# A change to a kernel

A Trainium2 kernel in Tile. Each change is traced through the code before it is run; then its result is given, and at the end why.

## The inputs

From the reference program:

~~~python
D_MODEL = 2048
BATCH = 1
SEQ = 256
DEPTH = 1
CHUNK = 64
SB_HEADS = 8
SB_HEAD_DIM = 128
SB_WIDTH = SB_HEADS * SB_HEAD_DIM
Q_BLOCK = 128
SGU_GROUPS = 8
SGU_GROUP_DIM = 128
SGU_WIDTH = SGU_GROUPS * SGU_GROUP_DIM
SGU_BLOCK = 128
N_BRANCHES = 2
IN_COLS = 3 * SB_WIDTH + 2 * SGU_WIDTH + N_BRANCHES * D_MODEL
N_GROUPS = 4
EXPERTS_PER_GROUP = 8
N_EXPERTS = N_GROUPS * EXPERTS_PER_GROUP
TOP_K_INNER = 2
D_EXPERT = 512
EXPERT_BLOCK = 128
LN_EPS = 1e-5
DEEPNORM_ALPHA = (2.0 * DEPTH) ** 0.25
DEEPNORM_BETA = (8.0 * DEPTH) ** -0.25
kernel_name = "chunk_causal_hybrid_sb_sgu_hmoe_deepnorm"
_drawn_inputs = setup_inputs
def setup_inputs(seed: int = 0) -> dict:
    key = jax.random.key(seed)
    ks = jax.random.split(key, 24)
    f32 = jnp.float32
    d = D_MODEL
    def nrm(k, shape, scale):
        return jax.random.normal(k, shape, f32) * scale
    return {
        "x": nrm(ks[0], (BATCH, SEQ, d), 1.0),
        "c": nrm(ks[1], (BATCH, d), 1.0),
        "w_ada": nrm(ks[2], (DEPTH, d, 6 * d), d ** -0.5),
        "b_ada": nrm(ks[3], (DEPTH, 6 * d), 0.01),
        "w_in": nrm(ks[4], (DEPTH, d, IN_COLS), d ** -0.5),
        "sgu_w": nrm(ks[5], (DEPTH, SGU_GROUPS, SGU_BLOCK, SGU_BLOCK), 0.5 * SGU_BLOCK ** -0.5),
        "sgu_b": 1.0 + nrm(ks[6], (DEPTH, SGU_GROUPS, SGU_BLOCK), 0.02),
        "sgu_ln_g": 1.0 + nrm(ks[7], (DEPTH, SGU_WIDTH), 0.02),
        "sgu_ln_b": nrm(ks[8], (DEPTH, SGU_WIDTH), 0.02),
        "w_proj_a": nrm(ks[9], (DEPTH, SB_WIDTH, d), SB_WIDTH ** -0.5),
        "w_proj_b": nrm(ks[10], (DEPTH, SGU_WIDTH, d), SGU_WIDTH ** -0.5),
        "w_out": nrm(ks[11], (DEPTH, d, d), DEEPNORM_BETA * d ** -0.5),
        "ln1_g": 1.0 + nrm(ks[12], (DEPTH, d), 0.02),
        "ln1_b": nrm(ks[13], (DEPTH, d), 0.02),
        "w_group": nrm(ks[14], (DEPTH, d, N_GROUPS), d ** -0.5),
        "b_group": nrm(ks[15], (DEPTH, N_GROUPS), 0.01),
        "w_router": nrm(ks[16], (DEPTH, d, N_EXPERTS), d ** -0.5),
        "b_router": nrm(ks[17], (DEPTH, N_EXPERTS), 0.01),
        "w_gate": nrm(ks[18], (DEPTH, N_EXPERTS, d, D_EXPERT), d ** -0.5),
        "w_up": nrm(ks[19], (DEPTH, N_EXPERTS, d, D_EXPERT), d ** -0.5),
        "w_down": nrm(ks[20], (DEPTH, N_EXPERTS, D_EXPERT, d), DEEPNORM_BETA * D_EXPERT ** -0.5),
        "ln2_g": 1.0 + nrm(ks[21], (DEPTH, d), 0.02),
        "ln2_b": nrm(ks[22], (DEPTH, d), 0.02),
    }
def setup_inputs(seed=0):
    import zlib
    import numpy as np
    out = dict(_drawn_inputs(seed))
    spreads = {}
    factors = {'b_ada': 4.654,
     'sgu_b': 8.0,
     'sgu_ln_g': 36.078,
     'sgu_ln_b': 36.112,
     'b_group': 64.0,
     'b_router': 19.984,
     'ln2_g': 7.489,
     'ln2_b': 7.803}
    for name, (base, spread) in spreads.items():
        noise = np.random.default_rng([zlib.crc32(name.encode()), seed]).standard_normal(out[name].shape)
        drawn = base * np.exp(spread * noise) if base else spread * noise
        out[name] = __import__('jax').numpy.asarray(drawn.astype(out[name].dtype))
    for name, factor in factors.items():
        out[name] = (out[name] * factor).astype(out[name].dtype)
    return out
~~~

## The kernel

This version passes the check below. Parts that the changes do not touch are left out, as marked.

~~~python
import math
from contextlib import ExitStack
import concourse.bass as bass
import concourse.tile as tile
from concourse import mybir
from concourse._compat import with_exitstack
F32 = mybir.dt.float32
F32R = mybir.dt.float32r
I32 = mybir.dt.int32
AF = mybir.ActivationFunctionType
ALU = mybir.AluOpType
AX = mybir.AxisListType
D = 2048
KT = 16
NT = 2
T = 256
H = 8
G = 8
NE = 32
EPS = 1e-5
ALPHA = 2.0 ** 0.25
FAR = 1000.0
NST = 4
NW = 6
NM8 = 8
NMORE = 2
ADA3 = (2, 1, 0, 0, 1, 1, 0, 1, 1, 1)
ADAM = (1, 1, 1, 1, 1, 1, 1, 1, 2, 1, 1, 1, 1, 1, 1, 1)
ADAO = (1, 1, 1, 1)
# ... lines 30 to 33 left out
HEADA = (1,) * 8
SLOTS = 512 + 64
WIDE = range(2, 26, 4)
@with_exitstack
def trunk_kernel(ctx, tc, x, c_t, w_ada1, w_ada2, b_ada, b_adac, w_in, sgu_wt, sgu_b, sgu_ln, w_pr, w_o, w_r, b_r,
                 w_gu, w_down, ln1_c, ln1_g, ln1_b, ln2_g, ln2_b, out):
    nc = tc.nc
    E = mybir.EngineType
    ctx.enter_context(tc.manual_schedule(engines={E.SP, E.Pool}))
    cp = ctx.enter_context(tc.tile_pool(name="consts", bufs=1))
    wk = ctx.enter_context(tc.tile_pool(name="work", bufs=1))
    ps = ctx.enter_context(tc.tile_pool(name="psum", bufs=1, space=bass.MemoryType.PSUM))
    V, S, P, TE = nc.vector, nc.scalar, nc.gpsimd, nc.tensor
    def m8(name, dt=F32):
        return wk.tile([128, D], dt, name=name, tag="m8", bufs=NM8)
    def w8(name, dt=F32):
        return wk.tile([128, D], dt, name=name, tag="w", bufs=NW)
    def k4(name, dt=F32):
        return wk.tile([128, 1024], dt, name=name, tag="k4", bufs=1)
    def k2(name, dt=F32):
        return wk.tile([128, 512], dt, name=name, tag="k2", bufs=4)
    def k1(name, dt=F32):
        return wk.tile([128, 256], dt, name=name, tag="k1", bufs=5)
    def pa(name):
        return ps.tile([128, 512], F32, name=name, tag="pa", bufs=4)
    def pb(name):
        return ps.tile([128, 512], F32, name=name, tag="pb", bufs=4)
    def blocks(t, n=4):
        return [t[:, 512 * i:512 * (i + 1)] for i in range(n)]
    def row_bcast(v):
        return bass.AP(tensor=v.tensor, offset=v.offset, ap=[[0, 128], [1, D]])
    ring = [cp.tile([128, D], F32, name=f"ring{i}") for i in range(NST)]
    at = [0]
    def chunk(src, cond=None):
        t = ring[at[0] % len(ring)]
        at[0] += 1
        dst = t if len(src.shape) == 2 else t.rearrange("p (a b) -> p a b", a=src.shape[1])
        if cond is None:
            nc.sync.dma_start(dst, src)
        else:
            nc.sync.dma_start(dst, src, cond=cond)
        return t
    nT = [m8(f"nT{i}") for i in range(2)]
    X = [m8(f"x{n}") for n in range(NT)]
    vt, sut, qT, kT_ = m8("vt"), m8("sut"), m8("qT"), m8("kT")
    l1c = sut[:, :2 * KT].rearrange("p (a k) -> p a k", a=2)
    cact = cp.tile([128, KT], F32, name="cact")
    S.dma_start(cact, c_t)
    S.dma_start(l1c, ln1_c)
    bcol = cp.tile([128, 6 * KT], F32, name="bcol")
    brc = cp.tile([36, 1], F32, name="brc")
    lnc = cp.tile([128, 2, G], F32, name="lnc")
    wr = cp.tile([128, KT, 39], F32, name="wr")
    ones = cp.tile([128, 128], F32, name="ones")
    V.memset(ones, 1.0)
    V.memset(wr[:, :, 38:39], 1.0)
    before = cp.tile([128, 128], F32, name="before")
    P.affine_select(before, ones, [[1, 128]], ALU.is_gt, 0.0, base=0, channel_multiplier=-1)
    notbefore = cp.tile([128, 128], F32, name="notbefore")
    V.tensor_scalar(notbefore, before, -1.0, 1.0, op0=ALU.mult, op1=ALU.add)
    ident = cp.tile([128, 128], F32, name="ident")
    P.affine_select(ident, ones, [[1, 128]], ALU.is_equal, 0.0, base=0, channel_multiplier=-1)
    quart = cp.tile([128, 1], F32, name="quart")
# ... lines 97 to 99 left out
    eps = cp.tile([128, 1], F32, name="eps")
    V.memset(eps, EPS)
    desc = cp.tile([128, 8], F32, name="desc")
    P.iota(desc, pattern=[[-1, 8]], base=8, channel_multiplier=0, allow_small_or_imprecise_dtypes=True)
    slotc = cp.tile([128, 11], F32, name="slotc")
# ... lines 105 to 113 left out
    place = cp.tile([32, NE], F32, name="place")
    V.memset(place[:, 0:1], NE - 1.0)
    for c0, c1, st, base, by in ((1, 2, 1, 6, 1), (2, 26, 4, 0, 1), (3, 27, 4, 7, 3), (4, 27, 4, 8, 3), (5, 27, 4, 9, 3),
                                 (26, 32, 1, 25, 1)):
        P.iota(place[:, c0:c1:st], pattern=[[by, (c1 - c0 + st - 1) // st]], base=base, channel_multiplier=0,
               allow_small_or_imprecise_dtypes=True)
    erow = cp.tile([32, NE], F32, name="erow")
    P.iota(erow, pattern=[[1, NE]], base=0, channel_multiplier=0, allow_small_or_imprecise_dtypes=True)
    ecol = cp.tile([32, 2], F32, name="ecol")
    P.iota(ecol, pattern=[[0, 2]], base=0, channel_multiplier=1, allow_small_or_imprecise_dtypes=True)
    V.memset(erow[:, 0:1], 1e6)
    V.memset(ecol[0:1, 1:2], 1e6)
    csg = cp.tile([128, KT], F32, name="csg")
    S.activation(csg, cact, AF.Silu)
    def stats(parts, name):
        st = wk.tile([128, 4, 6], F32, name=f"st_{name}", tag="st", bufs=4)
        for i, p in enumerate(parts):
            V.bn_stats(st[:, i], p)
        return moments(st, len(parts), name)
    def moments(st, n, name):
        mv = wk.tile([128, 4], F32, name=f"mv_{name}", tag="mv", bufs=4)
        V.bn_aggr(mv[:, 0:2], st[:, :n])
        S.activation(mv[:, 3:4], mv[:, 1:2], AF.Sqrt, bias=eps)
        V.reciprocal(mv[:, 2:3], mv[:, 3:4])
        return mv
    def norm_x():
        means = []
        for n in range(NT):
            mv = stats(blocks(X[n]), f"x{n}")
            V.tensor_scalar(X[n][:, :256], X[n][:, :256], mv[:, 0:1], mv[:, 2:3], op0=ALU.subtract, op1=ALU.mult)
            means.append(mv)
        for n in range(NT):
            mv = means[n]
            V.tensor_scalar(X[n][:, 256:], X[n][:, 256:], mv[:, 0:1], mv[:, 2:3], op0=ALU.subtract, op1=ALU.mult)
    def run_idle(to, n):
        for i in range(n):
            TE.matmul(to[:, :128], ones, ones, start=True, stop=True)
    def turn_x(kp):
        pt = pb(f"pt{kp}")
        for k in range(2):
            for n in range(NT):
                TE.transpose(pt[:, k * 256 + n * 128:k * 256 + (n + 1) * 128],
                             X[n][:, (2 * kp + k) * 128:(2 * kp + k + 1) * 128], ident)
        S.copy(nT[kp // 4][:, (kp % 4) * 512:(kp % 4 + 1) * 512], pt)
    def split(w):
        wh, wl = w8("wh", F32R), w8("wl", F32R)
        S.copy(wh, w)
        V.tensor_sub(wl, w, wh)
        return wh, wl
    def split_out(dh, dl, src):
        S.copy(dh, src)
        V.tensor_sub(dl, src, dh)
    def mm3(acc, lh, ll, rh, rl, first, last):
        TE.matmul(acc, lh, rh, start=first, stop=False)
        TE.matmul(acc, lh, rl, start=False, stop=False)
        TE.matmul(acc, ll, rh, start=False, stop=last)
    big = wk.tile([128, KT * SLOTS], F32R, name="hT", tag="big", bufs=1)
    hh, hl = big[:, :2 * D], big[:, 2 * D:4 * D]
    def hT(part, kt, c0=0, c1=256):
        return part[:, kt * 256 + c0:kt * 256 + c1]
    w_at = [0]
    early = []
    def in_chunk():
        i = w_at[0]
        w_at[0] += 1
        return split(early.pop(0) if early else chunk(w_in[i]))
    def row_part(accs, parts, kts, w, c0, first, last, begins=False):
        wh, wl = parts
        if begins:
# ... lines 183 to 188 left out
        for k, kt in enumerate(kts):
# ... lines 190 to 193 left out
    def col_part(accs, parts, kts, w, c0):
        wh, wl = parts
        for t in range(4):
            for k, kt in enumerate(kts):
                s = slice(k * w + c0 + t * 128, k * w + c0 + (t + 1) * 128)
                mm3(accs[t // 2][:, (t % 2) * 256:(t % 2 + 1) * 256], wh[:, s], wl[:, s], hT(hh, kt), hT(hl, kt),
                    k == 0, kt == kts[-1])
    def col_tile(name, parts=None):
        wh, wl = parts or in_chunk()
        acc = pa(name)[:, :256]
        for kt in range(KT):
            s = slice(kt * 128, (kt + 1) * 128)
            mm3(acc, wh[:, s], wl[:, s], hT(hh, kt), hT(hl, kt), kt == 0, kt == KT - 1)
        return acc
    cols = {n: cp.tile([128, KT], F32, name=n) for n in ("sh1", "sc1", "sh2", "sc2")}
    held = {}
    def ada_part(v, src, k0, wd, on_pe=False):
        on_pe = on_pe or v == 1
        pg = pb(f"pg{v}")
        comp = k2(f"comp{v}")[:, :wd]
        for i, a in enumerate(src):
            w = a if any(a is t for t in held.values()) else chunk(a)
            for k in range(D // wd):
                kt = D // wd * i + k
                col, ws = csg[:, kt:kt + 1], w[:, wd * k:wd * (k + 1)]
                if on_pe:
                    j = kt % 4
                    TE.matmul(pg[32 * j:32 * j + 32, :wd], col.to_broadcast([128, 32]), ws, start=kt < 4, stop=kt >= 12)
                elif kt == 0:
                    V.tensor_scalar(comp, ws, col, None, op0=ALU.mult)
# ... lines 224 to 228 left out
        if on_pe:
            S.copy(comp, pg[:, :wd])
        if held:
            yield
        if on_pe:
            pg = pb("pcols")
        for b in range(nb):
            TE.matmul(pg[:, b:b + 1], comp[:, b * 128:(b + 1) * 128], quart if on_pe else ones[:, 0:1],
                      start=True, stop=True)
        V.scalar_tensor_tensor(cols["sc1" if v == 1 else "sh1"][:, k0:k0 + nb], pg[:, 0:nb], float(v == 1),
                               bcol[:, v * KT + k0:v * KT + k0 + nb], op0=ALU.add, op1=ALU.add)
        yield
    def ada_half(f):
        for v in range(2):
            yield from ada_part(v, [w_ada1[v, 0, 2 * f + c] for c in range(2)], 2 * f, 256, True)
    def ada_stage(s):
        for v in range(2):
            yield from ada_part(v, [w_ada1[v, s, c] for c in range(4)], 4 * s, 512, s == 1)
    vtv = vt.rearrange("p (n c) -> p n c", n=NT)
    sva = [[pa(f"sv{g}{n}") for n in range(NT)] for g in range(2)]
    def park(dst, acc, first):
        if first:
            S.copy(dst, acc)
        else:
            V.tensor_add(dst, dst, acc)
    def in_stage(kts):
# ... lines 255 to 261 left out
        for kt in kts:
            t = nT[kt // 8][:, (kt % 8) * 256:(kt % 8 + 1) * 256]
            V.tensor_scalar(t, t, cols["sc1"][:, kt:kt + 1], cols["sh1"][:, kt:kt + 1], op0=ALU.mult, op1=ALU.add)
            split_out(hT(hh, kt), hT(hl, kt), t)
            if first and kt == 0:
                S.copy(wh[:, 1024:], w0[:, 1024:])
        V.tensor_sub(wl, w0, wh)
        coming, left = (wh, wl), 10 * 512 // w
        for dst in (None, sut, qT, kT_, vtv):
            for g in range(2):
                c0 = g * 512 % w
                if c0 == 0:
                    parts, left = coming, left - 1
                    coming = in_chunk() if left else None
                if dst is None:
                    row_part(sva[g], parts, kts, w, c0, first, last, first and g == 0)
                else:
                    accs = [pb(f"a{g}{n}") for n in range(2)]
                    if dst is vtv:
                        row_part(accs, parts, kts, w, c0, True, True)
                    else:
                        col_part(accs, parts, kts, w, c0)
                    for n in range(2):
                        park(dst[:, n, g * 512:(g + 1) * 512] if dst is vtv else
                             dst[:, (2 * g + n) * 512:(2 * g + n + 1) * 512], accs[n], first)
                yield
    gate1, gate2 = [None], [None]
    def ada_steps():
        for v in (2, 3, 4, 5):
# ... lines 291 to 294 left out
            for h in range(2):
                acc = k4(f"acc{v}")
                for a in range(8):
                    w = chunk(w_ada2[v - 2, h, a])
                    for k in range(2):
                        c, ws = csg[:, 2 * a + k:2 * a + k + 1], w[:, 1024 * k:1024 * (k + 1)]
                        if a == 0 and k == 0:
                            V.tensor_scalar(acc, ws, c, None, op0=ALU.mult)
                        else:
                            V.scalar_tensor_tensor(acc, ws, c, acc, op0=ALU.mult, op1=ALU.add)
                    yield
                pg = pb(f"pg{v}")
                if v in (2, 5):
                    for i in range(2):
                        j = 2 * h + i
                        TE.matmul(pg[32 * j:32 * j + 32, :], ones[:, :32], acc[:, 512 * i:512 * (i + 1)],
                                  start=True, stop=True)
                    V.tensor_add(comp[64 * h:64 * h + 64], comp[64 * h:64 * h + 64], pg[64 * h:64 * h + 64])
                    if h == 1:
                        (gate1 if v == 2 else gate2)[0] = comp
                else:
                    for b in range(8):
                        TE.matmul(pg[:, b:b + 1], acc[:, 128 * b:128 * (b + 1)], ones[:, 0:1], start=True, stop=True)
                    V.scalar_tensor_tensor(cols["sh2" if v == 3 else "sc2"][:, 8 * h:8 * h + 8], pg[:, 0:8],
                                           float(v == 4), bcol[:, v * KT + 8 * h:v * KT + 8 * h + 8],
                                           op0=ALU.add, op1=ALU.add)
                yield
    ada_it = ada_steps()
    def ada_step(n=1):
        for _ in range(n):
            next(ada_it, None)
    def grow(extra):
        nonlocal ring
        r = at[0] % len(ring)
        ring = ring[r:] + ring[:r] + extra
        at[0] = 0
    def shrink(gone):
        nonlocal ring
        r = at[0] % len(ring)
        ring = [t for t in ring[r:] + ring[:r] if not any(t is g for g in gone)]
        at[0] = 0
    def pull(n):
        for _ in range(n):
            next(ahead, None)
    nc.sync.dma_start(X[0], x[:128])
    nc.sync.dma_start(X[1], x[128:])
    held = {(v, c): chunk(w_ada1[v, 0, c]) for v, c in ((0, 0), (1, 0), (0, 1), (1, 1))}
# ... lines 342 to 349 left out
    run_idle(pb("idle"), 34)
    shift, scale = [ada_part(v, [held[v, c] for c in range(2)], 0, 256, True) for v in range(2)]
    turn_x(0)
    kst, lsum, gb = bcol[:, 32:37], bcol[:, 37:42], bcol[:, 80:96]
# ... lines 354 to 357 left out
    next(shift)
    next(scale)
    plsum = pb("plsum")
    TE.matmul(plsum[:, 0:3], ones, lsum[:, 0:3], start=True, stop=True)
# ... lines 362 to 368 left out
    next(shift)
    next(scale)
    next(shift)
    next(scale)
    TE.matmul(plsum[:, 4:6], ones, lsum[:, 3:5], start=True, stop=True)
    V.tensor_scalar(kst[:, 3:5], plsum[:, 4:6], 1.0 / D, None, op0=ALU.mult)
# ... lines 375 to 380 left out
    next(shift)
    next(scale)
    held.clear()
    turn_x(4)
# ... lines 385 to 387 left out
    nc.sync.dma_start(brc, b_r)
    more = [m8(f"ringa{i}") for i in range(NMORE)]
    grow(more)
    for kts, ahead, pace in (((0, 1), ada_half(1), PACE0), ((2, 3), ada_stage(1), PACE2),
                             (range(4, 8), ada_stage(2), PACE1), (range(8, 12), ada_stage(3), PACE3)):
        for i, _ in enumerate(in_stage(kts)):
            pull(pace[i])
            if kts[0] == 0 and i < 3:
                turn_x(5 + i)
        begin.close()
    shrink(more)
    sgu = m8("sgu")
    wst = sgu[:, :1024].rearrange("p (g t) -> p g t", g=G)
    bsg = sgu[:, 1024:].rearrange("p (g t) -> p g t", g=G)
# ... lines 402 to 405 left out
    def more_in(n):
        for i in range(n):
            next(last)
            ada_step(ADA3[n_in[0]])
            n_in[0] += 1
    more_in(4)
    V.memset(wst[64:128, :, 0:64], 0.0)
    for i in range(2):
        prs = pb(f"prs{i}")
        TE.matmul(prs, ones, sgu[:, i * 512:(i + 1) * 512], start=True, stop=True)
        for g in range(4 * i, 4 * i + 4):
            V.scalar_tensor_tensor(bsg[:, g], prs[:, (g - 4 * i) * 128:(g - 4 * i + 1) * 128], lnc[:, 1, g:g + 1],
                                   bsg[:, g], op0=ALU.mult, op1=ALU.add)
    sv = m8("sv")
    svv = sv.rearrange("p (n c) -> p n c", n=NT)
    for n in range(NT):
# ... lines 422 to 428 left out
    more_in(4)
    obh, obl = m8("obh", F32R), m8("obl", F32R)
    for g in range(G):
        pm = pb("pm")[:, :256]
# ... lines 433 to 440 left out
    more_in(2)
    oah, oal = m8("oah", F32R), m8("oal", F32R)
    qscale = 128.0 ** -0.5
    scr = m8("scr")
    tall = [[scr[:, 768 * (b % 2) + 384 * i:768 * (b % 2) + 384 * (i + 1)] for i in range(2)] for b in range(4)]
    for b in range(4):
        tall[b] += [t[:, 512 * b:512 * b + 384] for t in (qT, kT_)]
    def head_z(b):
        for i in range(2):
            h = 2 * b + i
            q, k = qT[:, h * 256:(h + 1) * 256], kT_[:, h * 256:(h + 1) * 256]
            z[i] = pb("z")[:, :384]
            TE.matmul(z[i][:, :256], k[:, :128], q, start=True, stop=True)
            TE.matmul(z[i][:, 256:], k[:, 128:], q[:, 128:], start=True, stop=True)
    def head_exp(b):
        for i in range(2):
            S.activation(tall[b][i], z[i], AF.Copy, scale=qscale)
            S.activation(tall[b][2 + i], z[i], AF.Abs, scale=qscale)
        for i in range(2):
            S.activation(tall[b][2 + i], tall[b][2 + i], AF.Exp, scale=-1.0)
    def head_ln(b):
        for i in range(2):
            zs, r = tall[b][i], tall[b][2 + i]
            S.activation(r, r, AF.Ln, bias=1.0)
            V.scalar_tensor_tensor(r, zs, 0.0, r, op0=ALU.max, op1=ALU.add)
            diag = r.rearrange("p (b t) -> p b t", b=3)[:, 0:3:2]
            V.tensor_mul(diag, diag, before[:, None, :].to_broadcast([128, 2, 128]))
    def head_sum(b):
        for i in range(2):
            zs, sp = tall[b][i], tall[b][2 + i]
            cs = pb("cs")[:, :384]
            TE.matmul(cs[:, :256], notbefore, sp[:, :256], start=True, stop=False, skip_group_check=True)
            TE.matmul(cs[:, 128:256], ones, sp[:, 256:], start=False, stop=True, skip_group_check=True)
            TE.matmul(cs[:, 256:], notbefore, sp[:, 256:], start=True, stop=True, skip_group_check=True)
            V.tensor_sub(zs, zs, cs)
            dg = zs.rearrange("p (b t) -> p b t", b=3)[:, 0:3:2]
            V.scalar_tensor_tensor(dg, notbefore[:, None, :].to_broadcast([128, 2, 128]), -1e30, dg, op0=ALU.mult,
                                   op1=ALU.add)
    def head_weights(b):
        for i in range(2):
            S.activation(tall[b][i], tall[b][i], AF.Exp)
    def head_out(b):
        for i in range(2):
            h, w = 2 * b + i, tall[b][i]
            o = pb("o")[:, :256]
            TE.matmul(o, vtv[:, 0, h * 128:(h + 1) * 128], w[:, :256], start=True, stop=False, skip_group_check=True)
            TE.matmul(o[:, 128:], vtv[:, 1, h * 128:(h + 1) * 128], w[:, 256:], start=False, stop=True,
                      skip_group_check=True)
            split_out(oah[:, h * 256:(h + 1) * 256], oal[:, h * 256:(h + 1) * 256], o)
# ... lines 490 to 517 left out
    heads.close()
    mh = [m8(f"mh{i}", F32R) for i in range(2)]
    ml = [m8(f"ml{i}", F32R) for i in range(2)]
    def mT(part, kt, c0=0, c1=256):
        return part[kt // 8][:, (kt % 8) * 256 + c0:(kt % 8) * 256 + c1]
    for i in range(KT):
# ... lines 524 to 532 left out
        for b, (oh, ol, sg) in enumerate(((oah, oal, sa), (obh, obl, sb))):
            acc = pa(f"pr{i}{b}")[:, :256]
            for k in range(8):
                s = slice((b * 8 + k) * 128, (b * 8 + k + 1) * 128)
                t = slice(k * 256, (k + 1) * 256)
                mm3(acc, wh[:, s], wl[:, s], oh[:, t], ol[:, t], k == 0, k == 7)
            V.tensor_mul(sg, sg, acc)
# ... lines 540 to 542 left out
    big = wk.tile([128, KT * SLOTS], F32, name="tl", tag="big", bufs=1)
    t_ = [big[:, n * D:(n + 1) * D] for n in range(NT)]
    l1g, l1b = big[:, 2 * D:3 * D], big[:, 3 * D:4 * D]
    for n in range(NT):
        S.dma_start(t_[n], x[n * 128:(n + 1) * 128])
    S.dma_start(l1g, row_bcast(ln1_g))
    S.dma_start(l1b, row_bcast(ln1_b))
    g1 = m8("g1")
    def gate1_rows(j):
        pe = pb("pe")
        TE.matmul(pe, ident[32 * j:32 * j + 32, 32 * j:32 * j + 1].to_broadcast([32, 128]),
                  gate1[0][32 * j:32 * j + 32, :], start=True, stop=True)
        S.copy(g1[:, j * 512:(j + 1) * 512], pe)
    dummy = cp.tile([128, 1], F32, name="dummy")
    st1 = [wk.tile([128, 4, 6], F32, name=f"st_t{n}", tag="st", bufs=4) for n in range(NT)]
    s4 = bcol[:, 58:66].rearrange("p (n g) -> p n g", n=NT)
    mvt = bcol[:, 86:94].rearrange("p (n a) -> p n a", n=NT)
    def residual(g, n, acc):
        s = slice(g * 512, (g + 1) * 512)
        V.tensor_mul(acc, acc, g1[:, s])
        V.scalar_tensor_tensor(t_[n][:, s], t_[n][:, s], ALPHA, acc, op0=ALU.mult, op1=ALU.add)
        V.bn_stats(st1[n][:, g], t_[n][:, s])
    def gained(g, n):
        s = slice(g * 512, (g + 1) * 512)
        tg = k2("tg") if g < 3 else last_g[:, 512 * n:512 * (n + 1)]
        V.tensor_mul(tg, t_[n][:, s], l1g[:, s])
        S.activation(tg, tg, AF.Square, scale=D ** -0.5, accum_out=s4[:, n, g:g + 1])
    plT = pb("plT")[:39, :256]
    def turn(kp):
        pt = pb(f"ptr{kp}")
        for k in range(2):
            for n in range(NT):
                TE.transpose(pt[:, k * 256 + n * 128:k * 256 + (n + 1) * 128],
                             t_[n][:, (2 * kp + k) * 128:(2 * kp + k + 1) * 128], ident)
        tT = k2("tT")
        S.copy(tT, pt)
        return tT
    def route(kp, tT):
        for k in range(2):
            kt = 2 * kp + k
            TE.matmul(plT, wr[:, kt], tT[:, k * 256:(k + 1) * 256], start=kt == 0, stop=kt == KT - 1)
    c4 = cp.tile([36, 4], F32, name="c4")
    rowc = cp.tile([128, 4, 36], F32, name="rowc")
    def fold_shift():
        pr0 = pb("pr0")
        for kt in range(KT):
            TE.matmul(pr0[:36, 0:1], wr[:, kt, :36], cols["sh2"][:, kt:kt + 1], start=kt == 0, stop=kt == KT - 1)
        V.tensor_add(c4[:, 3:4], pr0[:36, 0:1], brc)
        V.tensor_mul(wr[:, :, :36], wr[:, :, :36], cols["sc2"][:, :, None].to_broadcast([128, KT, 36]))
    def fold_scale():
        pr1 = pb("pr1")
        for kt in range(KT):
            TE.matmul(pr1[:36, 0:3], wr[:, kt, :36], wr[:, kt, 36:39], start=kt == 0, stop=kt == KT - 1)
        V.tensor_copy(c4[:, 0:3], pr1[:36, 0:3])
        V.tensor_mul(wr[:, :, :36], wr[:, :, :36], wr[:, :, 37:38].to_broadcast([128, KT, 36]))
        V.tensor_scalar(wr[:, :, 38], gb, 2.0 / D, None, op0=ALU.mult)
        V.tensor_scalar(wr[:, :, 36], wr[:, :, 37], 1.0 / D, None, op0=ALU.mult)
        V.scalar_tensor_tensor(wr[:, :, 37], wr[:, :, 37], -2.0 / D, wr[:, :, 37], op0=ALU.mult, op1=ALU.mult)
    def fold_rows():
        prc = pb("prc")
        for i in range(4):
            TE.transpose(prc[:, i * 64:i * 64 + 36], c4[:, i:i + 1].to_broadcast([36, 128]), ident[:36, :36])
        V.tensor_copy(rowc, prc[:, :256].rearrange("p (i e) -> p i e", i=4)[:, :, :36])
    for g in range(4):
        accs = [pa(f"y{g}{n}") for n in range(NT)]
        for q in range(4):
            wh, wl = split(chunk(w_o[g * 4 + q]))
            for n in range(NT):
                for k in range(4):
                    kt = 4 * q + k
                    s = slice(k * 512, (k + 1) * 512)
                    mm3(accs[n], mT(mh, kt, n * 128, n * 128 + 128), mT(ml, kt, n * 128, n * 128 + 128),
                        wh[:, s], wl[:, s], kt == 0, kt == KT - 1)
            ada_step(ADAO[g])
            if q == 2:
                gate1_rows(g)
            if g < 2 and q in (1, 3):
                (fold_shift, int, fold_scale, fold_rows)[2 * g + q // 2]()
        if g < 3:
# ... lines 622 to 624 left out
        if g == 2:
            S.activation(dummy, st1[1][:, 2, 0:1], AF.Sqrt, bias=eps, scale=0.0)
        if g > 0:
            for kp in (2 * g - 2, 2 * g - 1):
                route(kp, turn(kp))
    ctx.enter_context(tc.manual_schedule(engines={E.PE, E.Activation, E.DVE}))
    xa = [w8(f"xa{n}") for n in range(NT)]
    nh = [m8(f"nh{n}", F32R) for n in range(NT)]
    nl = [m8(f"nl{n}", F32R) for n in range(NT)]
    nst = at[0] % NST
    ring = ring[nst:] + ring[:nst]
    ring += [w8(f"ringw{i}") for i in range(4)] + [m8(f"ringm{i}") for i in range(4)]
    at[0] = 0
    def sources(e):
        return [w_gu[e, c] for c in range(8)] + [w_down[e, j * 128:(j + 1) * 128] for j in range(4)]
    def load(src, cond=None, new=()):
        t = [chunk(a, None if c in new else cond) for c, a in enumerate(src)]
        return t[:8], t[8:]
    def some(i):
        return nc.sync.value_load(cnt[:1, CS + i:CS + i + 1], min_val=0, max_val=T) > 0
    def load_place(i):
        e = nc.sync.value_load(cnt[:1, ES + i:ES + i + 1], min_val=0, max_val=NE - 1)
        return load([a.rearrange("a p c -> (a p) c") for a in sources(bass.ds(e, 1))], some(i), (8, 9) if i == 1 else ())
    w0 = sources(0)
    first_weights = load(w0[7::-1] + w0[8:])
    first_weights = first_weights[0][::-1], first_weights[1]
    rows = bcol[:, 78:86].rearrange("p (a n) -> p a n", a=4)
    nm2, r2, nb, mr = rows[:, 0], rows[:, 1], rows[:, 2], rows[:, 3]
    mt, rt1 = mvt[:, :, 0], mvt[:, :, 2]
    def moments_t(n):
        V.bn_aggr(mvt[:, n, 0:2], st1[n])
        S.activation(mvt[:, n, 3:4], mvt[:, n, 1:2], AF.Sqrt, bias=eps)
    def norm(b, n):
        s = slice(512 * b, 512 * (b + 1))
        V.scalar_tensor_tensor(xa[n][:, s], t_[n][:, s], mt[:, n:n + 1], l1g[:, s], op0=ALU.subtract, op1=ALU.mult)
        V.scalar_tensor_tensor(xa[n][:, s], xa[n][:, s], rt1[:, n:n + 1], l1b[:, s], op0=ALU.mult, op1=ALU.add)
    def normed(b, n):
        s = slice(512 * b, 512 * (b + 1))
        for dst in (nh[n], t_[n]):
            S.activation(dst[:, s], xa[n][:, s], AF.Identity, bias=nb[:, n:n + 1], scale=r2[:, n:n + 1])
    def second():
        s1, s2, s3 = [pl[:, :128].rearrange("p (n e) -> p n e", n=NT)[:, :, 36 + i] for i in range(3)]
# ... lines 667 to 670 left out
        V.tensor_reduce(s4s, s4, axis=AX.X, op=ALU.add)
# ... lines 672 to 680 left out
        V.tensor_scalar(a, a, kst[:, 4:5], 0.0, op0=ALU.add, op1=ALU.max)
        S.activation(w, a, AF.Sqrt, bias=eps)
    def part(n):
        V.scalar_tensor_tensor(tmp[:, n], rowc[:, 1], mr[:, n:n + 1], rowc[:, 0], op0=ALU.mult, op1=ALU.add)
    def logits(n):
        V.scalar_tensor_tensor(tmp[:, n], rowc[:, 2], nm2[:, n:n + 1], tmp[:, n], op0=ALU.mult, op1=ALU.add)
        V.scalar_tensor_tensor(lg[:, n], pl[:, n * 64:n * 64 + 36], rt1[:, n:n + 1], tmp[:, n], op0=ALU.mult, op1=ALU.add)
    def rt(shape, name):
        return wk.tile([128] + shape, F32, name=name, tag=name)
# ... lines 690 to 715 left out
    P.iota(ioslot, pattern=[[1, 512]], base=0, channel_multiplier=0, allow_small_or_imprecise_dtypes=True)
# ... lines 717 to 729 left out
    def first_max(vals, w, name):
        m = rt([NT, 1], name + "m")
        V.tensor_reduce(m, vals, axis=AX.X, op=ALU.max)
        oh = rt([NT, w], name + "o")
        V.tensor_tensor(oh, vals, m.to_broadcast([128, NT, w]), op=ALU.is_equal)
        V.tensor_mul(oh, oh, desc[:, None, :w].to_broadcast([128, NT, w]))
        f = rt([NT, 1], name + "f")
        V.tensor_reduce(f, oh, axis=AX.X, op=ALU.max)
        V.tensor_tensor(oh, oh, f.to_broadcast([128, NT, w]), op=ALU.is_equal)
        return m, oh
    gl = lg[:, :, 0:4]
    gm, go = first_max(gl, 4, "g")
    gob = go[:, :, :, None].to_broadcast([128, NT, 4, 8])
    el = rw[:, 0].rearrange("p n (g e) -> p n g e", g=4)
    V.tensor_mul(el, lg[:, :, 4:36].rearrange("p n (g e) -> p n g e", g=4), gob)
    ig = rt([NT, 8], "ig")
    V.tensor_reduce(ig, el.rearrange("p n g e -> p n e g"), axis=AX.X, op=ALU.add)
    m1, o1 = first_max(ig, 8, "e1")
    ig2 = rt([NT, 8], "ig2")
# ... lines 749 to 760 left out
    pk = pb("pk")
    TE.matmul(pk[:, :96], before, eh.rearrange("p a e -> p (a e)"), start=True, stop=False, skip_group_check=True)
    TE.matmul(pk[:, 32:64], ones, eh[:, 0], start=False, stop=False, skip_group_check=True)
    TE.matmul(pk[:, :96], cntT, before[:NE, None, :NE].to_broadcast([NE, 3, NE]), start=False, stop=True,
              skip_group_check=True)
    for n in range(NT):
# ... lines 767 to 769 left out
    V.tensor_tensor(ge, gl, gm.to_broadcast([128, NT, 4]), op=ALU.subtract)
    S.activation(ge, ge, AF.Exp)
    w2 = rt([NT, 1], "w2")
    V.tensor_sub(w2, m2, m1)
    S.activation(w2, w2, AF.Exp)
    def low(i):
        for n in range(NT):
            s = slice(512 * i, 512 * (i + 1))
            V.tensor_sub(nl[n][:, s], t_[n][:, s], nh[n][:, s])
    low(3)
    pos = pk[:, :64].rearrange("p (n e) -> p n e", n=NT)
    for k in range(2):
        V.tensor_mul(pp[:, k], ee[:, k], pos)
    p2 = rt([2, NT], "p2")
    V.tensor_reduce(p2, pp, axis=AX.X, op=ALU.add)
    hot = k4("hot", F32R)
    for n in range(NT):
        ht = k2("ht")
        V.tensor_scalar(ht, ioslot, p2[:, 0, n:n + 1], None, op0=ALU.is_equal)
        V.scalar_tensor_tensor(hot[:, n * 512:(n + 1) * 512], ioslot, p2[:, 1, n:n + 1], ht, op0=ALU.is_equal,
                               op1=ALU.add)
    cnt = cp.tile([128, 5 * NE + 8], I32, name="cnt")
    CS, FS, ES, LS, AS, VM, WS = 0, NE, 2 * NE, 3 * NE, 4 * NE, 5 * NE, 5 * NE + 2
    first = rt([NE], "first")
    V.tensor_copy(first, pk[:, 64:96])
    kr, kc = bcol[:32, :NE], bcol[:32, NE:NE + 4]
    srt = notbefore[:32].rearrange("p (a e) -> p a e", a=4)
    V.scalar_tensor_tensor(kr, pk[:NE, 96:128], float(NE), erow, op0=ALU.mult, op1=ALU.subtract)
    V.scalar_tensor_tensor(kc[:, 0:1], cntT[:, 0:1], float(NE), ecol[:, 1:2], op0=ALU.mult, op1=ALU.subtract)
    V.tensor_tensor(srt[:, 0], pk[:NE, 64:96], ident[:NE, :NE], op=ALU.mult)
    V.tensor_scalar(kr, kr, kc[:, 0:1], None, op0=ALU.is_gt)
    V.tensor_reduce(kc[:, 2:3], srt[:, 0], axis=AX.X, op=ALU.add)
    V.tensor_reduce(kc[:, 1:2], kr, axis=AX.X, op=ALU.add)
    for j, v in ((1, kc[:, 2:3]), (0, cntT[:, 0:1]), (2, ecol[:, 0:1])):
        V.tensor_scalar(srt[:, j], place, kc[:, 1:2], v, op0=ALU.is_equal, op1=ALU.mult)
    V.tensor_scalar(srt[:, 3], place, kc[:, 1:2], None, op0=ALU.is_equal)
    def by_place():
        psrt = pb("psrt")
        TE.matmul(psrt[:, :96], ones[:NE], srt[:, 0:3].rearrange("p a e -> p (a e)"), start=True, stop=True)
        V.tensor_copy(cnt[:, :3 * NE], psrt[:, :96])
        V.tensor_scalar(cnt[:, WS:WS + 6], psrt[:, NE + 2:NE + 26:4], 32.0, 512.0, op0=ALU.add, op1=ALU.min)
    xs = big.rearrange("p (k s) -> p k s", k=KT)
    def left_over():
        lv = pp[:, 0]
        V.tensor_scalar(lv[:, 0], cnt[:, CS:CS + NE], 32.0, None, op0=ALU.is_gt)
        V.memset(lv[:, 0, 2:26:4], 0.0)
        V.tensor_scalar(lv[:, 1], cnt[:, CS:CS + NE], 96.0, None, op0=ALU.is_gt)
        V.tensor_copy(cnt[:, LS:LS + NE], lv[:, 0])
        V.tensor_add(lv[:, 1], lv[:, 1], lv[:, 0])
        V.tensor_copy(cnt[:, AS:AS + NE], lv[:, 1])
        V.tensor_reduce(lv[:, 0, 1:2], lv[:, 1], axis=AX.X, op=ALU.max)
        V.tensor_tensor(lv[:, 0, 0:1], lv[:, 0, 1:2], cnt[:, CS + 28:CS + 29], op=ALU.max)
        V.tensor_copy(cnt[:, VM:VM + 2], lv[:, 0, 0:2])
    def gather(kt):
        pg = pb("pgat")
        s = slice(kt * 128, (kt + 1) * 128)
        for n in range(NT):
            TE.matmul(pg, nh[n][:, s], hot[:, n * 512:(n + 1) * 512], start=n == 0, stop=False)
            TE.matmul(pg, nl[n][:, s], hot[:, n * 512:(n + 1) * 512], start=False, stop=n == NT - 1)
        if kt % 2:
            V.tensor_scalar(xs[:, kt, :512], pg, cols["sc2"][:, kt:kt + 1], cols["sh2"][:, kt:kt + 1], op0=ALU.mult,
                            op1=ALU.add)
        else:
            S.activation(xs[:, kt, :512], pg, AF.Identity, bias=cols["sh2"][:, kt:kt + 1],
                         scale=cols["sc2"][:, kt:kt + 1])
    rwe = k2("rwe")
    rwT = k2("rwT")
    def weights():
        pg_ = rt([NT, 1], "pgrp")
        V.tensor_reduce(pg_, ge, axis=AX.X, op=ALU.add)
        V.reciprocal(pg_, pg_)
        w1 = rt([NT, 1], "w1")
        V.tensor_scalar(w1, w2, 1.0, None, op0=ALU.add)
        V.reciprocal(w1, w1)
        V.tensor_mul(w1, w1, pg_)
        V.tensor_mul(w2, w2, w1)
        V.tensor_mul(pp[:, 0], ee[:, 0], w1.to_broadcast([128, NT, NE]))
        V.tensor_mul(pp[:, 1], ee[:, 1], w2.to_broadcast([128, NT, NE]))
        V.tensor_add(rw[:, 1], pp[:, 0], pp[:, 1])
        far = rt([NT, NE], "far")
        V.tensor_scalar(far, eh[:, 0:2], -FAR, FAR, op0=ALU.mult, op1=ALU.add)
        V.tensor_tensor(far, far, first[:, None, :].to_broadcast([128, NT, NE]), op=ALU.subtract)
        V.tensor_tensor(rw[:, 0], pos, far, op=ALU.add)
    def weights_turned():
        prt = pb("prt")
        for a in range(2):
            for n in range(NT):
                TE.transpose(prt[:32, a * 256 + n * 128:a * 256 + (n + 1) * 128], rw[:, a, n], ident)
        V.tensor_copy(rwe[:32], prt[:32, :])
        pro = pb("pro")
        TE.matmul(pro[:32], srt[:, 3], rwe[:32], start=True, stop=True)
        V.tensor_copy(rwT[:32], pro[:32, :])
    misc, y4 = m8("misc"), m8("y4")
    g64 = misc[:, :1024].rearrange("p (b c) -> p b c", b=2)
    xnb = [misc[:, 1024 + 512 * i:1536 + 512 * i].rearrange("p (k s) -> p k s", k=KT) for i in range(2)]
    ring[8:8] = [m8(f"ringl{i}") for i in range(2)]
    at[0] = 0
    def gate2_halves():
        for b in range(2):
            for h in range(2):
                j = 2 * b + h
                for r in range(2):
                    S.copy(g64[64 * h + 32 * r:64 * h + 32 * r + 32, b], gate2[0][32 * j:32 * j + 32, :])
    xw = k4("xw").rearrange("p (k s) -> p k s", k=KT)
    def slot_rows(psl, col, sl=None):
        sl = k1("sl") if sl is None else sl
        V.tensor_scalar(sl, psl[:, :256], slotc[:, col:col + 1], None, op0=ALU.is_equal)
        V.tensor_mul(sl, sl, psl[:, 256:])
        return sl
    def expert(gu, dn, narrow=None, wide=None, order=range(8), before_c=None, in_chain=None, own=None):
        def gate_up(acc, tiles, x, c, k, i):
            w = gu[c].rearrange("p (k a f) -> p k a f", k=2, a=2)[:, k]
            m = 128 // tiles
            f = 512 // tiles
            for j in range(tiles):
                TE.matmul(acc[m * j:m * j + m, :2 * f].rearrange("p (a f) -> p a f", a=2), x[:, 2 * c + k],
                          w[:, :, f * j:f * (j + 1)], start=i + k == 0, stop=i + k == 8)
        def hidden(acc, w):
            sg, hb, hbT = [own[0][:, 256 * i:256 * (i + 1)] for i in range(3)] if own else \
                (k1("sg"), k1("hb"), k1("hbT"))
            S.activation(sg[:, :w], acc[:, :w], AF.Silu)
            V.tensor_mul(hb[:, :w], sg[:, :w], acc[:, w:2 * w])
            return hb, hbT
        def turned(hb, hbT, w):
            pt = pa("ptr")
            for i in range(w // 128):
                TE.transpose(pt[:, i * 128:(i + 1) * 128], hb[:, i * 128:(i + 1) * 128], ident)
            S.copy(hbT[:, :w], pt[:, :w])
            return hbT
        pn = narrow and pa("pgun")
        pw = wide and pa("pguw")
        for i, c in enumerate(order):
            if before_c:
                before_c(i)
            for k in range(2):
                if narrow:
                    gate_up(pn, 4, narrow[0], c, k, i)
            for k in range(2):
                if wide:
                    gate_up(pw, 2, xw, c, k, i)
        hn = narrow and hidden(pn, 128)
        hw = wide and hidden(pw, 256)
        extra = in_chain and in_chain()
        if wide:
            psl = wide[0]()
        hn = narrow and turned(*hn, 128)
        hw = wide and turned(*hw, 256)
        if wide:
            sl = [slot_rows(psl, wide[1] + h, own and own[0][:, 1024 + 256 * h:1280 + 256 * h]) for h in range(2)]
        pdn = narrow and pa("pdn")
        pdw = wide and [pb(f"pdw{b}") for b in range(2)]
        for j in range(4):
            for n in range(4):
                d = dn[j][:, 512 * n:512 * (n + 1)]
                if narrow:
                    TE.matmul(pdn[32 * n:32 * n + 32, :], hn[:, 32 * j:32 * j + 32], d, start=j == 0, stop=j == 3)
            for n in range(4):
                d = dn[j][:, 512 * n:512 * (n + 1)]
                if wide:
                    l = hw[:, (j % 2) * 128 + 64 * (j // 2):(j % 2) * 128 + 64 * (j // 2) + 64]
                    TE.matmul(pdw[n // 2][64 * (n % 2):64 * (n % 2) + 64, :], l, d, start=j == 0, stop=j == 3)
        if wide:
            ys = []
            for b in range(2):
                y = own[1][:, 512 * b:512 * (b + 1)] if own else k2("yw")
                V.tensor_mul(y, pdw[b], g64[:, b])
                ys.append(y)
            for n in range(NT):
                for j in range(4):
                    po = pb("po")
                    TE.matmul(po, sl[j % 2][:, n * 128:(n + 1) * 128], ys[j // 2], start=True, stop=True)
                    s = xa[n][:, 512 * j:512 * (j + 1)]
                    V.tensor_add(s, s, po)
        if narrow:
            el = narrow[1]
            if el is None:
                yl = k2("yl")
                V.tensor_mul(yl, pdn, gate2[0])
                return extra, yl
            for n in range(4):
                V.tensor_mul(y4[32 * el:32 * el + 32, 512 * n:512 * (n + 1)], pdn[32 * n:32 * n + 32, :],
                             gate2[0][32 * n:32 * n + 32, :])
        return extra
    def sel_rows(lhs):
        psl = pb("psl")
        TE.matmul(psl, lhs, rwT[:32], start=True, stop=True)
        return psl
    def rows0(c):
        if c == 0:
            norm(2, 0)
            normed(2, 0)
            gather(15)
            norm(2, 1)
            normed(2, 1)
            by_place()
            gather(14)
            low(2)
        if c in (0, 1):
            for n in range(NT):
                norm(1 - c, n)
                normed(1 - c, n)
        if c in (1, 2):
            low(2 - c)
        if c == 2:
            for n in range(NT):
                S.activation(xa[n], xa[n], AF.Copy, scale=ALPHA)
        if c == 3:
            P.memset(xs[:, :, 512:], 0.0)
            P.memset(y4, 0.0)
        if c < 7:
            gather(13 - 2 * c)
            gather(12 - 2 * c)
        if c == 2:
            weights()
        if c == 5:
            weights_turned()
        if c == 6:
            left_over()
    def leftovers():
        r, own = ring, (y4, misc[:, 1024:])
        with tc.For_i(0, NE, 1) as i:
            va = nc.values_load(cnt[:1, bass.ds(i + AS, 1)], min_val=0, max_val=2)
            with tc.If(va > 0):
                es = nc.sync.value_load(cnt[:1, bass.ds(i + ES, 1)], min_val=0, max_val=NE - 1)
                for t, src in zip(r, sources(bass.ds(es, 1))):
                    nc.sync.dma_start(t, src.rearrange("a p c -> (a p) c"))
                ev = nc.vector.value_load(cnt[:1, bass.ds(i + ES, 1)], min_val=0, max_val=NE - 1)
                rc = wk.tile([128, 2, NT], F32, name="rc", tag="rc")
                V.tensor_copy(rc, rw[:, :, :, bass.ds(ev, 1)].rearrange("p a n e -> p a (n e)"))
                def rows():
                    psl = pb("pslf")
                    for n in range(NT):
                        for a in range(2):
                            TE.transpose(psl[:, a * 256 + n * 128:a * 256 + (n + 1) * 128],
                                         rc[:, a, n:n + 1].to_broadcast([128, 128]), ident)
                    return psl
                def rest(j):
                    off = 32 + 64 * j
                    f = nc.vector.value_load(cnt[:1, bass.ds(i + FS, 1)], min_val=0, max_val=512 - off - 1)
                    V.tensor_copy(xw, xs[:, :, bass.ds(f + off, 64)])
                    expert(r[:8], r[8:], None, (rows, 1 + 2 * j), own=own)
                vl = nc.values_load(cnt[:1, bass.ds(i + LS, 1)], min_val=0, max_val=1)
                with tc.If(vl > 0):
                    rest(0)
                vc = nc.values_load(cnt[:1, bass.ds(i + CS, 1)], min_val=0, max_val=T)
                with tc.If(vc > 96):
                    rest(1)
                    with tc.If(vc > 160):
                        rest(2)
                        with tc.If(vc > 224):
                            rest(3)
        for n in range(NT):
            for b in range(4):
                s = xa[n][:, 512 * b:512 * (b + 1)]
                V.tensor_reduce(s12[:, 0, n, b:b + 1], s, axis=AX.X, op=ALU.add)
                squares(n, b, s, pb("sq"))
    expert(*first_weights, (xs[:, :, :32], 0), order=range(7, -1, -1), before_c=rows0)
    gate2_halves()
    s12 = bcol[:, 40:56].rearrange("p (a n b) -> p a n b", a=2, n=NT)
    nsh = bcol[:, 56:58]
    V.tensor_scalar(nsh, nm2, ALPHA, None, op0=ALU.mult)
    def squares(n, b, s, to):
        S.activation(to, s, AF.Square, bias=nsh[:, n:n + 1], accum_out=s12[:, 1, n, b:b + 1])
    def add_four(sl, y=None, rows=128):
        for n in range(NT):
            for b in range(4):
                po = pb("po")
                s = xa[n][:, 512 * b:512 * (b + 1)]
                if y is None:
                    TE.matmul(po, sl[:rows, n * 128:(n + 1) * 128], y4[:rows, 512 * b:512 * (b + 1)], start=True,
                              stop=True)
                else:
                    r = slice(32 * b, 32 * b + 32)
                    TE.matmul(po, sl[r, n * 128:(n + 1) * 128], y[r], start=True, stop=True)
                V.scalar_tensor_tensor(s, po, 1.0, s, op0=ALU.mult, op1=ALU.add, accum_out=s12[:, 0, n, b:b + 1])
                squares(n, b, s, po)
    def at_place(i, in_chain=None, alone=False):
        gu, dn = load_place(i)
        f = nc.gpsimd.value_load(cnt[:1, FS + i:FS + i + 1], min_val=0, max_val=512)
        P.tensor_copy(xnb[i % 2], xs[:, :, bass.ds(f, 32)])
        wide = None
        if i in WIDE:
            f = nc.gpsimd.value_load(cnt[:1, WS + i // 4:WS + i // 4 + 1], min_val=32, max_val=512)
            P.tensor_copy(xw, xs[:, :, bass.ds(f, 64)])
            wide = lambda: sel_rows(ident[:32, i:i + 1].to_broadcast([32, 128])), 1
        return expert(gu, dn, (xnb[i % 2], None if alone else i % 4), wide, in_chain=in_chain)
    def group(q):
        def sel_four():
            t = k1("selt")[:32, :128]
            V.tensor_copy(t.rearrange("p (e s) -> p e s", s=32), ident[:32, 4 * q:4 * q + 4, None].to_broadcast([32, 4, 32]))
            return sel_rows(t)
        for i in range(max(1, 4 * q), 4 * q + 3):
            psl = at_place(i, sel_four if i == 26 else None)
        if q == 6:
            add_four(slot_rows(psl, 0), rows=96)
            tc.mark_branch_hint_location("rare", hint="LikelyTaken", engines=(E.PE, E.Activation, E.DVE))
            sl, yl = at_place(27, lambda: slot_rows(sel_rows(ident[:32, 27:28].to_broadcast([32, 128])), 0), alone=True)
            S.activation(dummy, eps, AF.Sqrt)
            add_four(sl, yl)
# ... lines 1069 to 1073 left out
    def moments_2():
        V.tensor_reduce(m12, s12, axis=AX.X, op=ALU.add)
        V.scalar_tensor_tensor(mv[:, 1], m12[:, 0], 1.0 / D, nsh, op0=ALU.mult, op1=ALU.add)
        V.tensor_scalar(mv[:, 0], m12[:, 0], 1.0 / D, None, op0=ALU.mult)
        V.tensor_mul(mv[:, 1], mv[:, 1], mv[:, 1])
        V.scalar_tensor_tensor(mv[:, 2], m12[:, 1], 1.0 / D, mv[:, 1], op0=ALU.mult, op1=ALU.subtract)
        S.activation(mv[:, 3], mv[:, 2], AF.Sqrt, bias=eps)
        V.reciprocal(mv[:, 3], mv[:, 3])
    l2 = []
    def load_l2():
        nonlocal ring
        for v in (ln2_g, ln2_b):
            l2.append(chunk(row_bcast(v)))
        r = at[0] % len(ring)
        ring = ring[r:] + ring[:r - 2]
        at[0] = 0
    for q in range(5):
# ... lines 1091 to 1108 left out
    for n in range(NT):
        for b in range(4):
            t = xa[n][:, 512 * b:512 * (b + 1)]
            V.scalar_tensor_tensor(t, t, mv[:, 0, n:n + 1], l2g[b], op0=ALU.subtract, op1=ALU.mult)
            V.scalar_tensor_tensor(t, t, mv[:, 3, n:n + 1], l2b[b], op0=ALU.mult, op1=ALU.add)
            if b % 2 or n and b > 1:
                c0 = 512 * b if n and b > 1 else 512 * b - 512
                (nc.sync if b % 2 else nc.scalar).dma_start(out[n * 128:(n + 1) * 128, c0:512 * (b + 1)],
                                                            xa[n][:, c0:512 * (b + 1)])
def _lay(i):
    import numpy as np
    def a(name):
        return np.asarray(i[name])
    w = a("w_in")[0]
    def turned(c0, n):
        return w[:, c0:c0 + n * 128].reshape(16, 128, n, 128).transpose(2, 1, 0, 3).reshape(n, 128, 2048)
    def rows(m, c0, n):
        return m[:, c0:c0 + n * 512].reshape(4, 4, 128, n, 512).transpose(3, 0, 2, 1, 4).reshape(n * 4, 128, 2048)
# ... lines 1127 to 1151 left out
def kernel(**inputs):
    import concourse.bacc as _bacc
    from concourse.bass_utils import run_bass_kernel_spmd as _run
    nc = _bacc.Bacc("TRN2", target_bir_lowering=False, num_devices=1)
    arrays = {f"in_{n}": v for n, v in _lay(inputs).items()}
    args = [nc.dram_tensor(n, v.shape, mybir.dt.from_np(v.dtype), kind="ExternalInput").ap()
            for n, v in arrays.items()]
    args.append(nc.dram_tensor("out_0", (256, 2048), F32, kind="ExternalOutput").ap())
    with tile.TileContext(nc) as tc:
        trunk_kernel(tc, *args)
    r = _run(nc, [arrays], core_ids=[0])
    return r.results[0]["out_0"].reshape(1, 256, 2048)
~~~

## The check

Each version is built for the chip and then run in the instruction-level simulator with its race detector on. The run must end, and the outputs must be finite and agree with the reference within bounds. A version can fail by a data race, a semaphore race, a deadlock, NaN or inf, wrong values, a read of memory that it has not written, or a refusal by the build. The simulator fills memory that was never written with NaN and refuses most reads of bytes that still belong to an earlier tile. Tile gives a tile its slot at its first write; tiles of one tag take their slots in the order in which the code first writes them, while other ready work may be reordered; a deadlock over slots is found when the kernel is built.

## Change 1, to the kernel above

~~~diff
--- before.py
+++ after.py
@@ -820,6 +820,13 @@
         V.tensor_reduce(lv[:, 0, 1:2], lv[:, 1], axis=AX.X, op=ALU.max)
         V.tensor_tensor(lv[:, 0, 0:1], lv[:, 0, 1:2], cnt[:, CS + 28:CS + 29], op=ALU.max)
         V.tensor_copy(cnt[:, VM:VM + 2], lv[:, 0, 0:2])
+    def gather_0(kt):
+        pg = pb("pgat0")[:, :32]
+        s = slice(kt * 128, (kt + 1) * 128)
+        for n in range(NT):
+            TE.matmul(pg, nh[n][:, s], hot[:, n * 512:n * 512 + 32], start=n == 0, stop=False)
+            TE.matmul(pg, nl[n][:, s], hot[:, n * 512:n * 512 + 32], start=False, stop=n == NT - 1)
+        S.activation(xnb[0][:, kt], pg, AF.Identity, bias=cols["sh2"][:, kt:kt + 1], scale=cols["sc2"][:, kt:kt + 1])
     def gather(kt):
         pg = pb("pgat")
         s = slice(kt * 128, (kt + 1) * 128)
@@ -958,11 +965,11 @@
         if c == 0:
             norm(2, 0)
             normed(2, 0)
-            gather(15)
+            gather_0(15)
             norm(2, 1)
             normed(2, 1)
             by_place()
-            gather(14)
+            gather_0(14)
             low(2)
         if c in (0, 1):
             for n in range(NT):
@@ -970,15 +977,11 @@
                 normed(1 - c, n)
         if c in (1, 2):
             low(2 - c)
-        if c == 2:
-            for n in range(NT):
-                S.activation(xa[n], xa[n], AF.Copy, scale=ALPHA)
         if c == 3:
-            P.memset(xs[:, :, 512:], 0.0)
             P.memset(y4, 0.0)
         if c < 7:
-            gather(13 - 2 * c)
-            gather(12 - 2 * c)
+            gather_0(13 - 2 * c)
+            gather_0(12 - 2 * c)
         if c == 2:
             weights()
         if c == 5:
@@ -1023,7 +1026,15 @@
                 s = xa[n][:, 512 * b:512 * (b + 1)]
                 V.tensor_reduce(s12[:, 0, n, b:b + 1], s, axis=AX.X, op=ALU.add)
                 squares(n, b, s, pb("sq"))
-    expert(*first_weights, (xs[:, :, :32], 0), order=range(7, -1, -1), before_c=rows0)
+    def some_rows():
+        for kt in range(4):
+            gather(kt)
+    expert(*first_weights, (xnb[0], 0), order=range(7, -1, -1), before_c=rows0, in_chain=some_rows)
+    for kt in range(4, KT):
+        gather(kt)
+    P.memset(xs[:, :, 512:], 0.0)
+    for n in range(NT):
+        S.activation(xa[n], xa[n], AF.Copy, scale=ALPHA)
     gate2_halves()
     s12 = bcol[:, 40:56].rearrange("p (a n b) -> p a n b", a=2, n=NT)
     nsh = bcol[:, 56:58]
~~~

### Trace

1. The diff, hunk by hunk.
- Hunk 1 adds `gather_0`: a tile of PSUM tag `pb` cut to 32 columns, four matmuls on `nh`, `nl`, `hot`, and a ScalarE write to `xnb[0][:, kt]`, which lies in `misc` (tag `m8`).
- Hunk 2 swaps `gather(15)` and `gather(14)` for `gather_0` at `c == 0`.
- Hunk 3 removes the `ALPHA` scaling of `xa` and the memset of `xs[:, :, 512:]` from `rows0`, and swaps the other gathers.
- Hunk 4 adds `some_rows` (`gather(0..3)`) as `in_chain`, feeds the first expert from `xnb[0]`, then runs `gather(4..15)`, the memset and the scaling. It touches `big`, `xa` (tag `w`) and `pb`.

2. Does `xnb[0]` fit as an operand? It is `misc[:, 1024:1536]` viewed as `[128, 16, 32]`, so `xnb[0][:, kt]` is `[128, 32]` fp32, the shape of `pg`. `gate_up` takes `x[:, 2 * c + k]` as the stationary operand. Before, that was `xs[:, kt, :32]` from the second `big`, declared `F32`. `misc = m8("misc")` is `F32` too. In the matmuls `nh`, `nl` and `hot` are all `F32R`, with 32 output columns on 128 partitions inside one bank. ScalarE reads PSUM and writes SBUF, with `[128,1]` bias and scale from `cols`. Each operand is legal for its engine.

3. Are the flags in `gather_0` right? The order is n=0 high (`start=True`), n=0 low, n=1 high, n=1 low (`stop=True`). The Trainium skill, "PSUM — Partial Sum Buffer", states that the first matmul of a group clears the written-bits of its whole bank on the 32-partition quadrants it writes. Each `pb` tile is 512 fp32, a full bank, and the four matmuls stand together in the code. No other group opens in that bank between them.

4. Is every `xnb[0][:, kt]` written before its read? `order` runs c = 7..0, and `before_c(i)` is passed i.
- i=0 writes kt 15, 14, 13, 12; `gate_up` reads 14, 15.
- i=1 writes 11, 10; reads 12, 13.
- i=3 writes 7, 6; reads 8, 9.
- i=6 writes 1, 0; reads 2, 3.
- i=7 writes nothing; reads 0, 1.

All 16 blocks are written at least as early as their reads.

5. Are the inputs of `gather_0` ready? Block kt needs column block b = kt // 4 of `nh` and `nl`.
- kt 15..12 need b=3. `low(3)` precedes `hot`. `normed(3, n)` is not printed; it lies in a part left out, and the diff does not move it.
- kt 11..8 need b=2, written at i=0 by `normed(2, n)` and `low(2)`.
- kt 7..4 need b=1: `normed` at i=0, `low(1)` at i=1, first use at i=3.
- kt 3..0 need b=0: `normed` at i=1, `low(0)` at i=2, first use at i=5.

The columns `hot[:, n * 512:n * 512 + 32]` are the first 32 of what `gather` multiplied, so the values equal the old `xs[:, kt, :32]`.

6. Does the late `gather` overwrite live data in `big`? A row of `xs` is 576 columns. `t_` and `l1g`/`l1b` fill columns 0..8191. Their last readers in `rows0` are `norm(0, n)` at i=1 and `low(0)` at i=2. All gathers now come after i=7. The memset writes columns 576·kt+512..575 of each row, later still. The readers of `xs`, in `at_place` and `rest`, come after both, so all 9216 columns are written first. The moved scaling reads `xa`, fully written by `norm`, and its next printed user is the `tensor_add` in a wide expert. Removing these blocks removes no manual waits.

7. What happens to the slots of tag `m8`? This is the moved first write. `NM8 = 8`. Before the change, `misc` was first written by `gate2_halves()` after the first expert. It is now first written by `gather_0(15)` at i=0, when `nh[0]`, `nh[1]`, `nl[0]`, `nl[1]` are live. The ring is built as 4 constant tiles, `ringw0..3`, then `ringm0..3`, 12 entries in all. `first_weights = load(...)` takes 12 chunks, so all four `ringm` tiles are written. Ring entries 8..11 receive `w0[8:]`, the `w_down` blocks, which become `dn[0..3]`. The count is 4 + 4 = 8 live `m8` tiles. Earlier tiles (`mh`, `ml`, `g1`) must be released for these to be placed. `misc` is a ninth tile.

8. Which of the eight can be released before `misc` is written? A slot is freed only after the tile's last access.
- `ringm0..3` are read by the down matmuls of the first expert. They stay in `ring`, and `chunk` writes them again for every later place. They live to the end.
- `nh[n]` and `nl[n]` are read by `gather_0(15)` itself, by `gather_0(14..0)`, and now last by `gather(15)` after the expert.

None of the eight is free at i=0.

9. How did the passing version place `y4`, `misc`, `ringl0` and `ringl1`? The last read of `nh`/`nl` was `gather(0)` at i=6, which freed four slots for exactly these four tiles. `P.memset(y4, 0.0)` at i=3 is a Pool instruction and could wait for that release. Nothing needed `y4` until the expert's closing `tensor_mul`, and the gathers did not depend on it. The count 4 + 4 agrees with `NM8 = 8` and leaves no spare slot.

10. Does the new order close a cycle?
- The activation writing `xnb[0][:, 15]` waits for an `m8` slot, which needs `gather(15)` in the final loop.
- `manual_schedule(engines={E.PE, E.Activation, E.DVE})` is entered before this part. Its name points to code order, under which `gather(15)` stands behind `gate_up`, which reads `xnb[0]`.
- The PSUM slots close the cycle without that reading. Each `pgat0` tile is released only by its activation into `misc`, and `pb` has 4 slots, with tiles first written in code order. `gather_0(15)`, `(14)`, `(13)` and `(12)` take four slots and hold them (`psrt` passes between them). `gather_0(11)` gets no slot, nor does any later `pgat`.

So `nh` and `nl` are never released, and `misc` is never placed.

11. The remaining places.
- `y4` has the same trouble. Its write in the first expert, `V.tensor_mul(y4[...], pdn[...], ...)`, now precedes `gather(4..15)` in the code, and odd gathers evacuate on VectorE.
- `xnb[0]` is next written by `at_place(2)`, after the first expert's reads of the same tile.
- `some_rows` returns `None` into `extra`, which the caller drops.
- No new SBUF space is added.
- The parts of `group` and of the routing that are left out allocate nothing that could free an `m8` slot sooner in the printed lifetimes.

12. Weighing. Operands, flags, values and first writes all hold (steps 2 to 6). The fault is the ninth live `m8` tile: `misc` needs a slot that only the release of `nh`/`nl` gives, and that release depends on work stuck behind the write to `misc`. It is certain on every schedule, and `y4` repeats it further on. A deadlock over slots is found when the kernel is built, so it should be met before any instruction runs. The forecast is a deadlock.

Verdict before the run: it deadlocks (chance of passing: 4 in 100).

### Result

The version deadlocked.

~~~text
DeadlockException: Deadlock detected!
Tile misc_6650 (needed by I-6665, InstActivation from kernel.py::829) is waiting for a slot of tag 'm8' of pool 'work' (bufs=8); all of that tag's slots are held by nh0_6425, nh1_6426, nl0_6427, nl1_6428, ringm0_6433, ringm1_6434, ringm2_6435, ringm3_6436.
Tile pgat0_6696 (needed by I-6697, InstMatmult from kernel.py::827) is waiting for a slot of tag 'pb' of pool 'psum' (bufs=4); all of that tag's slots are held by pgat0_6660, pgat0_6674, pgat0_6690, pk_6602.
If the tiles on a line above must be live at the same time, raise bufs= for their tag or give some of them another tag.
  line 1171, in kernel: with tile.TileContext(nc) as tc:
~~~

## Trying a fix

Steps 7 to 11 found this fault: `misc_6650` is the ninth `m8` tile, and `pgat0_6696` starves behind it. The repair needs operand space outside `m8`, here the unused `xs` columns 512 to 543, and for `y4` every `gather` before its `tensor_mul`.

~~~diff
--- before.py
+++ after.py
@@ -827,5 +827,5 @@
             TE.matmul(pg, nh[n][:, s], hot[:, n * 512:n * 512 + 32], start=n == 0, stop=False)
             TE.matmul(pg, nl[n][:, s], hot[:, n * 512:n * 512 + 32], start=False, stop=n == NT - 1)
-        S.activation(xnb[0][:, kt], pg, AF.Identity, bias=cols["sh2"][:, kt:kt + 1], scale=cols["sc2"][:, kt:kt + 1])
+        S.activation(xs[:, kt, 512:544], pg, AF.Identity, bias=cols["sh2"][:, kt:kt + 1], scale=cols["sc2"][:, kt:kt + 1])
     def gather(kt):
         pg = pb("pgat")
@@ -1028,9 +1028,7 @@
                 squares(n, b, s, pb("sq"))
     def some_rows():
-        for kt in range(4):
+        for kt in range(KT):
             gather(kt)
-    expert(*first_weights, (xnb[0], 0), order=range(7, -1, -1), before_c=rows0, in_chain=some_rows)
-    for kt in range(4, KT):
-        gather(kt)
+    expert(*first_weights, (xs[:, :, 512:544], 0), order=range(7, -1, -1), before_c=rows0, in_chain=some_rows)
     P.memset(xs[:, :, 512:], 0.0)
     for n in range(NT):
~~~

No `m8` tile is first written before `y4`, and the last reads of `nh` and `nl` now precede its `tensor_mul`, so four slots come free as before. The spare columns overlap `t_`, `l1g` and `l1b`, but each block lands after their last readers there; the memset follows the expert. No space is added. A second fault in a part left out remains possible but looks unlikely. Chance of passing: 86 in 100.

The patched version passed the check.

The run confirms that both edits together remove the deadlock; it was not run on a chip. The patch cures the fault but gives up part of the change: `gather(4..15)` now precede the first expert's transposes and down matmuls. "No `m8` tile is first written before `y4`" is false: `nh`, `nl` and `ringm0..3` are; it holds for `misc`, `ringl0` and `ringl1`. Whether `y4` alone deadlocks is not proven. That the blocks of kt 13 and kt 9 land after the last readers of `l1b` and `l1g` there rests on `norm(3, n)`, which is in a part left out.

## Why change 1 failed

A tile takes its slot at its first write and gives it back after its last access, so when all slots of its tag are held, at least one holder must reach its last access without that write. Change 1 left none: `ringm0..3` stay in use, and the last reads of `nh` and `nl`, in `gather(15)`, waited behind the write to `misc`. In the passing kernel `gather(0)` ended the use of `nh` and `nl` before `gate2_halves()` first wrote `misc`, and before the first expert's `tensor_mul` into `y4`.

The same rule covers `y4`: the change also put the `tensor_mul`, which needs the memset that first writes `y4`, ahead of the last gathers; no run tested that order alone.

On a chip. The build stops while the instructions are being ordered, so no program exists and nothing reaches a chip.

The trace in hindsight. Step 7 decided it: the count of eight live `m8` tiles, with `misc` as the ninth, holds. Step 10 is false in "`gather_0(15)`, `(14)`, `(13)` and `(12)` take four slots". `pk`, still to be read by `weights()` at `c == 2`, holds one slot, so three `pgat0` tiles fill the tag and the fourth waits, which in code order is kt 12 and not kt 11. Its reading of `manual_schedule` was a guess, but the message confirms the PSUM half of the cycle. Step 5 rested on the left-out `normed(3, n)`, and step 11 on left-out parts of `group` and of the routing. Step 8 is false in "for every later place": with `ringl0` and `ringl1` the ring has 14 entries and a place takes 12 chunks, so not every place writes all four `ringm` tiles; that they outlive the new first write of `misc` holds. The `y4` order of step 11 is absent from the patched version, where every gather precedes that `tensor_mul`.

To carry over. When a change makes a tile's first write earlier or another tile's last read later, count the live tiles of that tag at the new first write against `bufs`, including long-lived holders such as `pk`. If they exceed `bufs`, check that a slot comes free without waiting for that write.
